# Silu-gate kernel: input and output buffers moved from fixed SBUF tensors to rotating tile pools, and the first input load moved to the program's opening block by a finalize hook

A Trainium2 kernel in Tile, reviewed for correctness before it was run.

## The reference

~~~python
import numpy as np
def setup_inputs():
    batch, seq, dim = (32, 512, 2048)
    return {'x': np.random.randn(batch, seq, dim).astype(np.float32)}
def reference(x: np.ndarray) -> np.ndarray:
    half_dim = x.shape[-1] // 2
    x1, x2 = (x[..., :half_dim].copy(), x[..., half_dim:].copy())
    silu_x1 = x1 * (1 / (1 + np.exp(-x1)))
    return (silu_x1 * x2).astype(np.float32)
import numpy as _np_drawn
_drawn = setup_inputs
def setup_inputs():
    _np_drawn.random.seed(145520721)
    return _drawn()
~~~

## The kernel before

This version passed the check below.

~~~python
from contextlib import ExitStack
import concourse.bass as bass
import concourse.tile as tile
from concourse import bass_utils, mybir
from concourse._compat import with_exitstack
@with_exitstack
def kernel_body(
    ctx: ExitStack,
    tc: tile.TileContext,
    x: bass.AP,
    out: bass.AP,
):
    nc = tc.nc
    P = nc.NUM_PARTITIONS
    x_flat = x.flatten_outer_dims()
    out_flat = out.flatten_outer_dims()
    num_rows, in_cols = x_flat.shape
    half = in_cols // 2
    dt = x_flat.dtype
    K = 8
    KC = 2
    PLAN = [K] * (num_rows // (P * K))
    xs = [nc.alloc_sbuf_tensor(f"xs{j}", [P, K, in_cols], dt).ap() for j in range(2)]
    os = [nc.alloc_sbuf_tensor(f"os{j}", [P, K, half], dt).ap() for j in range(2)]
    plan = []
    row = 0
    for k in PLAN:
        plan.append((row, k))
        row += P * k
    assert row == num_rows
    n_tiles = len(plan)
    def view(flat, i):
        row0, k = plan[i]
        return flat[row0:row0 + P * k].rearrange("(p k) d -> p k d", k=k)
    ctx.enter_context(tc.manual_schedule())
    loaded = {}
    def load(i):
        xt = xs[i % 2]
        nc.scalar.dma_start(out=xt[:, :plan[i][1], :], in_=view(x_flat, i))
        loaded[i] = xt
    load(0)
    load(1)
    for i in range(n_tiles):
        k = plan[i][1]
        xt = loaded.pop(i)
        last = i == n_tiles - 1
        ov = view(out_flat, i)
        ot = os[i % 2]
        for c in range(0, k, KC):
            ce = min(c + KC, k)
            nc.scalar.activation(
                out=ot[:, c:ce, :],
                in_=xt[:, c:ce, :half],
                func=mybir.ActivationFunctionType.Silu,
            )
            nc.vector.tensor_mul(
                out=ot[:, c:ce, :],
                in0=ot[:, c:ce, :],
                in1=xt[:, c:ce, half:],
            )
            if last:
                nc.sync.dma_start(out=ov[:, c:ce, :], in_=ot[:, c:ce, :])
        if not last:
            nc.sync.dma_start(out=ov, in_=ot[:, :k, :])
        if i + 2 < n_tiles:
            load(i + 2)
_INS = ['x']
_OUTS = [((32, 512, 1024), 'float32')]
def kernel(**inputs):
    import numpy as _np
    import concourse.bacc as _bacc
    import concourse.tile as _tile
    from concourse import mybir as _mybir
    from concourse.bass_utils import run_bass_kernel_spmd as _run
    nc = _bacc.Bacc("TRN2", target_bir_lowering=False, num_devices=1)
    arrays, args = {}, []
    for name in _INS:
        a = _np.ascontiguousarray(inputs[name])
        if a.dtype.kind in "iu":
            a = a.astype(_np.int64)
        arrays[f"in_{name}_dram"] = a
        args.append(nc.dram_tensor(f"in_{name}_dram", a.shape, _mybir.dt.from_np(a.dtype), kind="ExternalInput").ap())
    for i, (shape, dtype) in enumerate(_OUTS):
        dt = _mybir.dt.from_np(_np.dtype(dtype))
        args.append(nc.dram_tensor(f"out_{i}_dram", shape, dt, kind="ExternalOutput").ap())
    with _tile.TileContext(nc) as tc:
        kernel_body(tc, *args)
    r = _run(nc, [arrays], core_ids=[0])
    got = tuple(r.results[0][f"out_{i}_dram"] for i in range(len(_OUTS)))
    return got[0]
~~~

## The change

The kernel computes `silu(x1) * x2` over 16 tiles of 1024 rows, with double-buffered loads on the ScalarE queue and stores on the SyncE queue. This version takes its buffers from two pools of two slots each instead of hand-allocated tensors, so slot reuse is tracked per tile. A finalize hook also moves the first load out of the body block to just before ScalarE's drain in the opening block. Its fixed DMA latency then overlaps the start-up barrier.

~~~diff
--- before.py
+++ after.py
@@ -2,8 +2,17 @@
 import concourse.bass as bass
 import concourse.tile as tile
 from concourse import bass_utils, mybir
 from concourse._compat import with_exitstack
+def issue_ahead_of_the_first_barrier(nc):
+    head, body = nc.main_func.blocks[:2]
+    load = next(ins for ins in body.instructions if type(ins).__name__ == "InstDMACopy")
+    at = next(
+        j for j, ins in enumerate(head.instructions)
+        if ins.engine == load.engine and type(ins).__name__ == "InstDrain"
+    )
+    body.instructions = [ins for ins in body.instructions if ins.name != load.name]
+    head.instructions = head.instructions[:at] + [load] + head.instructions[at:]
 @with_exitstack
 def kernel_body(
     ctx: ExitStack,
     tc: tile.TileContext,
@@ -19,10 +28,10 @@
     dt = x_flat.dtype
     K = 8
     KC = 2
     PLAN = [K] * (num_rows // (P * K))
-    xs = [nc.alloc_sbuf_tensor(f"xs{j}", [P, K, in_cols], dt).ap() for j in range(2)]
-    os = [nc.alloc_sbuf_tensor(f"os{j}", [P, K, half], dt).ap() for j in range(2)]
+    in_pool = ctx.enter_context(tc.tile_pool(name="in_pool", bufs=2))
+    out_pool = ctx.enter_context(tc.tile_pool(name="out_pool", bufs=2))
     plan = []
     row = 0
     for k in PLAN:
         plan.append((row, k))
@@ -31,12 +40,13 @@
     n_tiles = len(plan)
     def view(flat, i):
         row0, k = plan[i]
         return flat[row0:row0 + P * k].rearrange("(p k) d -> p k d", k=k)
+    nc.at_finalize(issue_ahead_of_the_first_barrier)
     ctx.enter_context(tc.manual_schedule())
     loaded = {}
     def load(i):
-        xt = xs[i % 2]
+        xt = in_pool.tile([P, K, in_cols], dt, name="xt")
         nc.scalar.dma_start(out=xt[:, :plan[i][1], :], in_=view(x_flat, i))
         loaded[i] = xt
     load(0)
     load(1)
@@ -44,9 +54,9 @@
         k = plan[i][1]
         xt = loaded.pop(i)
         last = i == n_tiles - 1
         ov = view(out_flat, i)
-        ot = os[i % 2]
+        ot = out_pool.tile([P, K, half], dt, name="ot")
         for c in range(0, k, KC):
             ce = min(c + KC, k)
             nc.scalar.activation(
                 out=ot[:, c:ce, :],
~~~

## The check

The check is the build for the chip, then a run in the instruction-level simulator with its race detector on. The run must end, and the outputs must be finite and agree with the reference within bounds. The ways it can end:

A. it passes
B. a data race: two accesses to the same memory (SBUF, PSUM or DRAM) that nothing orders, a PSUM bank conflict among them
C. a semaphore race: a wait that different increments can meet, or an increment or clear that is not ordered with a wait and can change what the wait sees
D. deadlock or hang: instructions wait on each other for ever, whether the build finds the cycle, the simulator stops, or the run times out
E. NaN or inf turns up in an output or on the way
F. wrong values: finite, but they differ from the reference by more than the check allows
G. a read of memory that was never written or still holds another tile's data, or an access out of bounds
H. the build refuses the kernel: no space, an operand or instruction that the hardware rules do not allow, or a check of the builder such as low-precision accumulation
I. the chip stops the program with an error

## The review, before the run

**The moved load.** This place deserves the least trust. `issue_ahead_of_the_first_barrier` takes the first `InstDMACopy` of `body` and puts it before the first ScalarE `InstDrain` of `head`. In traced order that copy is `load(0)`. `manual_schedule()` should keep that order, and every store follows later compute.

- Source: `x` is an external input, which nothing in the program writes.
- Destination: slot 0 of `in_pool`. `load(0)` is its first user, so it needs no wait on an earlier reader or writer. Opening-block setup could touch only memory outside the pools.
- Readers: the activations read `xt[:, c:ce, :half]` and the multiplies read `xt[:, c:ce, half:]`. Their waits on the load's completion count stay in `body`. The Trainium skill's DMA page says the full 16 means all data has landed. Moving the copy leaves its increment unchanged, so the total is the same and only arrives earlier.
- Queue order: `load(0)` was already ScalarE's first DMA, so its order against `load(1)` does not change.
- Drain and barrier: the barrier does not wait for the transfer, and no reader depends on the barrier for this data.

The danger would be a clear of the load's semaphore in `head` or early in `body`, which the early increment could precede. The code shows no such clear. Clearing at the kernel tail would come after every wait. Another risk is tile bookkeeping that marks slot 0 unwritten at an event in `body`, after the moved write. The write still carries its own tile, so this looks unlikely.

**Builder mechanics.** The hook needs two blocks, a ScalarE drain in the first and the DMA in the second. Without that drain or that DMA, `next` raises StopIteration and the build stops. It rebuilds both lists by assignment and removes the load by `ins.name`, so the load is neither duplicated nor lost.

**Space.** `xt` is 8 × 2048 × 4 = 64 KiB per partition, and two slots make 128 KiB. `ot` is 32 KiB, and two slots make 64 KiB. The total is 192 KiB against about 208 KiB usable on the Trainium skill's SBUF page. The fixed tensors took the same amount.

**Slot reuse, input.** There are 16384 / 1024 = 16 tiles. `load(i + 2)` is traced after all four activations and four multiplies of tile `i`, so every reader of tile `i` precedes the load that waits for its release. Loads 0 and 1 take the two free slots, and each later load waits for a tile whose readers are already in the program.

**Slot reuse, output.** The first activation of tile `i + 2` takes the slot of tile `i` and waits for store `i`. That store depends on the multiplies of tile `i`, which come earlier.

**Deadlock.** ScalarE order is acts 0, load 2, acts 1, load 3, acts 2, and so on. Load 2 waits for VectorE's multiplies of tile 0, which need only acts 0 and load 0. Acts 2 wait for store 0 on SyncE, which needs only those multiplies. Every wait points backward, so no cycle forms.

**Compute ordering.** Within a chunk, ScalarE writes `ot[:, c:ce, :]`, VectorE multiplies it in place at identical addresses, and the store reads it afterward. The tracked tile gives both edges. The last tile's per-chunk stores each read only their own finished chunk.

**Shapes and initialisation.** `K` = 8 and `KC` = 2 give chunks 0–2, 2–4, 4–6 and 6–8, so every byte of `ot` is written before its store. Source and output views use the same `(p k)` row mapping.

**Numerics.** The fp32 Silu and multiply are unchanged from the passing version. PSUM is not used.

No conflicting access or cycle was found. What remains is the unseen content of the opening block and the behaviour of the hook.

Chances: A 82%, B 3%, C 4%, D 2%, E 1%, F 1%, G 2%, H 4%, I 1%.

Forecast: A

## The result

The version passed the check. It also gave the right result on a Trainium2 chip.

## An earlier try

An earlier version of this change deadlocked:

~~~text
DeadlockException: Deadlock detected!
  line 100, in kernel: with _tile.TileContext(nc) as tc:
~~~

From that version to this one:

~~~diff
--- before.py
+++ after.py
@@ -3,6 +3,15 @@
 import concourse.tile as tile
 from concourse import bass_utils, mybir
 from concourse._compat import with_exitstack
+def issue_ahead_of_the_first_barrier(nc):
+    head, body = nc.main_func.blocks[:2]
+    load = next(ins for ins in body.instructions if type(ins).__name__ == "InstDMACopy")
+    at = next(
+        j for j, ins in enumerate(head.instructions)
+        if ins.engine == load.engine and type(ins).__name__ == "InstDrain"
+    )
+    body.instructions = [ins for ins in body.instructions if ins.name != load.name]
+    head.instructions = head.instructions[:at] + [load] + head.instructions[at:]
 @with_exitstack
 def kernel_body(
     ctx: ExitStack,
@@ -20,8 +29,8 @@
     K = 8
     KC = 2
     PLAN = [K] * (num_rows // (P * K))
-    xs = [nc.alloc_sbuf_tensor(f"xs{j}", [P, K, in_cols], dt).ap() for j in range(2)]
-    os = [nc.alloc_sbuf_tensor(f"os{j}", [P, K, half], dt).ap() for j in range(2)]
+    in_pool = ctx.enter_context(tc.tile_pool(name="in_pool", bufs=2))
+    out_pool = ctx.enter_context(tc.tile_pool(name="out_pool", bufs=2))
     plan = []
     row = 0
     for k in PLAN:
@@ -32,34 +41,21 @@
     def view(flat, i):
         row0, k = plan[i]
         return flat[row0:row0 + P * k].rearrange("(p k) d -> p k d", k=k)
+    nc.at_finalize(issue_ahead_of_the_first_barrier)
     ctx.enter_context(tc.manual_schedule())
     loaded = {}
     def load(i):
-        xt = xs[i % 2]
+        xt = in_pool.tile([P, K, in_cols], dt, name="xt")
         nc.scalar.dma_start(out=xt[:, :plan[i][1], :], in_=view(x_flat, i))
         loaded[i] = xt
-    landed = tc.alloc_semaphore("first_landed")
-    hook = nc.pop_inst_callback()
-    body = nc.cur_bb.bb
-    nc.scalar.dma_start(out=xs[0][:, :plan[0][1], :], in_=view(x_flat, 0)).then_inc(landed, 16)
-    first = body.instructions[-1]
-    body.instructions = body.instructions[:-1]
-    nc.push_inst_callback(hook)
-    head = nc.main_func.blocks[0]
-    at = next(
-        j for j, ins in enumerate(head.instructions)
-        if ins.engine == first.engine and type(ins).__name__ == "InstDrain"
-    )
-    head.instructions = head.instructions[:at] + [first] + head.instructions[at:]
-    loaded[0] = xs[0]
+    load(0)
     load(1)
-    nc.scalar.wait_ge(landed, 16)
     for i in range(n_tiles):
         k = plan[i][1]
         xt = loaded.pop(i)
         last = i == n_tiles - 1
         ov = view(out_flat, i)
-        ot = os[i % 2]
+        ot = out_pool.tile([P, K, half], dt, name="ot")
         for c in range(0, k, KC):
             ce = min(c + KC, k)
             nc.scalar.activation(
~~~

## Which parts matter

Each of these was run through the same check:

- the change without its part at lines 35 to 35 (from `ctx.enter_context(tc.manual_schedule())`) of the kernel before: passed the check

## Why

**The moved load and its readers.** In code order, `load(0)` comes first and the reads of `xt[:, c:ce, :half]` and `xt[:, c:ce, half:]` come later. The load is traced as an ordinary `nc.scalar.dma_start` into a pool tile, so its dependency edges are recorded with everything else. Scheduling happens when the `TileContext` closes.

The edit is registered by `nc.at_finalize(issue_ahead_of_the_first_barrier)`. By its name it acts after scheduling, though its exact moment is not shown. The hook then moves one instruction object between two lists: `body` loses it by `ins.name`, and `head` gains it at index `at`. Nothing in the hook touches the readers' waits or the load's increment. The increment only comes earlier.

**Why this load may move.** It is the first user of one of two free `in_pool` slots and its source is an external input. It therefore has no earlier reader, writer or store to wait for. A reused-slot load would be a bad choice. `load(i + 2)` at `i` = 0 needs VectorE's multiplies of tile 0, and those sit in the body behind the barrier. Placed before ScalarE's drain, it would wait for work that could not start until ScalarE passed that barrier (not run).

**Removal from the body.** The filter `ins.name != load.name` keeps the load single. Without it the same copy would be issued twice and would raise its count twice (not run).

**Pool slots.** Two `xt` slots and two `ot` slots come to 192 KiB per partition, as the fixed tensors did. `load(i + 2)` is traced after the last chunk of tile `i`, so every reader holding the slot precedes the load that waits for it. If that call moved above the chunk loop, the waiter would come first on ScalarE's queue and the activations holding the slot would come behind it. That is a cycle under the manual order (not run). With `bufs=1` for `in_pool`, `load(1)` would face the same cycle, since it is traced before tile 0 has any reader (not run).

For `ot`, the store of tile `i` comes before the first write of tile `i + 2`, so that wait also points backward.

**What the runs decide.** The version without the line that registers the hook passed, so the pools and schedule hold on their own. The full version passed too, so registering the hook broke neither the values nor the order in the simulator; no output printed here shows where the load ended up.

The earlier try also moved the first load, but in another way, and it deadlocked. It took out the instruction callback with `nc.pop_inst_callback()`, traced the load with `.then_inc(landed, 16)`, and lifted it out of `body` while tracing was still under way. It kept `nc.scalar.wait_ge(landed, 16)` in the body. In code order the load that makes the increment comes first and the wait later, both issued on ScalarE, so program order alone shows no cycle. The likeliest reading is that the build's deadlock search covered the wait but not the increment, which had left the body and was hidden from the tracker. The exception surfaced at `with _tile.TileContext(nc) as tc:`, where scheduling runs.

**What stays open.** The message names no instruction and no semaphore. The two versions differ in buffers, semaphore, callback and time of the edit all at once, so no run isolates the cause. The contents of the opening block are not shown. No timing is given, so any gain from the early issue is unmeasured.

## On a chip

The simulator pass left open whether anything on the chip resets the load's semaphore around the opening barrier, because the increment can now arrive before that barrier; the Trainium skill's DMA page asks that a DMA semaphore be 0 at its first use. This version also gave the right result on a Trainium2 chip, which supports this version for that run; whether it holds on every run rests on nothing shown.

## The review in hindsight

The forecast was right. The deciding step was "`load(0)` is its first user, so it needs no wait on an earlier reader or writer", together with "Their waits on the load's completion count stay in `body`." That identified the load as one that can be issued before the barrier, and the backward direction of every slot wait closed the question of a deadlock over slots. The run without the hook agrees with the slot analysis.

One step was thinner than it should have been. On tile bookkeeping the review said "The write still carries its own tile, so this looks unlikely." The stronger point was in `nc.at_finalize(...)`: the edit appears to come after dependencies, slots and waits have been worked out, so bookkeeping would no longer depend on which block holds the load. The review never asked when the hook runs. The deadlocked earlier try edited the block during tracing, so that question probably mattered, although no run isolates it.

The worry about a semaphore clear was left as "The code shows no such clear", which is a fair statement of what could be read.

## What to carry to other kernels

When a change moves an instruction across blocks, check whether it moves before or after scheduling, whether it carries any wait of its own, whether its increment and the waits on it stay intact, and whether anything it now runs ahead of clears its semaphore or touches its source or destination. Here a fully tracked load moved by a finalize hook passed, while an earlier try that hid the load from the tracker, lifted it out during tracing and waited by hand deadlocked at build. For rotating pools, place each slot's holder and its next user in code order and confirm that every wait points backward.
